# A change to a kernel

A Trainium2 kernel in raw Bass. Each change is traced through the code before it is run; then its result is given, and at the end why.

## The inputs

From the reference program:

~~~python
D_MODEL = 1024
BATCH = 1
SEQ = 1024
DEPTH = 1
CHUNK = 64
LEFT_CHUNKS = 8
BAND = LEFT_CHUNKS + 1
N_MEM = 256
D_MIX = D_MODEL
ATT_HEADS = 8
ATT_HEAD_DIM = 64
D_ATT = ATT_HEADS * ATT_HEAD_DIM
CONV_GROUPS = 8
CONV_GROUP_DIM = 64
D_CONV = CONV_GROUPS * CONV_GROUP_DIM
CONV_W = 3
MAX_REL = 256
N_REL = 2 * MAX_REL + 1
D_IN_PROJ = 3 * D_ATT + 3 * D_CONV
X_HEADS = 4
X_HEAD_DIM = 128
D_X = X_HEADS * X_HEAD_DIM
N_EXPERTS = 32
TOP_K = 4
D_FF = D_MODEL
SWIGLU_LIMIT = 7.0
SWIGLU_ALPHA = 1.702
EXPERT_BLOCK = 128
EPS = 1e-6
NEG_INF = -1e30
kernel_name = "hybrid_chunk_attn_shortconv_memxattn_moe"
_drawn_inputs = setup_inputs
def setup_inputs(seed: int = 0) -> dict:
    key = jax.random.key(seed)
    ks = jax.random.split(key, 26)
    f32 = jnp.float32
    def nrm(k, shape, scale):
        return jax.random.normal(k, shape, f32) * scale
    def gain(k, shape):
        return 1.0 + 0.1 * jax.random.normal(k, shape, f32)
    L = DEPTH
    return {
        "x": nrm(ks[0], (BATCH, SEQ, D_MODEL), 1.0),
        "mem": nrm(ks[1], (BATCH, N_MEM, D_MODEL), 1.0),
        "norm_mix_g": gain(ks[2], (L, D_MODEL)),
        "w_in": nrm(ks[3], (L, D_MODEL, D_IN_PROJ), D_MODEL ** -0.5),
        "q_norm_g": gain(ks[4], (L, ATT_HEAD_DIM)),
        "k_norm_g": gain(ks[5], (L, ATT_HEAD_DIM)),
        "rel_bias": nrm(ks[6], (L, ATT_HEADS, N_REL), 0.5),
        "conv_w": nrm(ks[7], (L, CONV_W, D_CONV), 0.5),
        "out_norm_a_g": gain(ks[8], (L, D_ATT)),
        "out_norm_b_g": gain(ks[9], (L, D_CONV)),
        "w_out": nrm(ks[10], (L, D_MIX, D_MODEL), D_MIX ** -0.5),
        "norm_xattn_g": gain(ks[11], (L, D_MODEL)),
        "norm_mem_g": gain(ks[12], (L, D_MODEL)),
        "w_xq": nrm(ks[13], (L, D_MODEL, D_X), D_MODEL ** -0.5),
        "w_xkv": nrm(ks[14], (L, D_MODEL, 2 * D_X), D_MODEL ** -0.5),
        "xq_norm_g": gain(ks[15], (L, X_HEAD_DIM)),
        "xk_norm_g": gain(ks[16], (L, X_HEAD_DIM)),
        "w_xo": nrm(ks[17], (L, D_X, D_MODEL), D_X ** -0.5),
        "norm_ffn_g": gain(ks[18], (L, D_MODEL)),
        "w_router": nrm(ks[19], (L, D_MODEL, N_EXPERTS), D_MODEL ** -0.5),
        "b_router": nrm(ks[20], (L, N_EXPERTS), 0.01),
        "w_gate_up": nrm(ks[21], (L, N_EXPERTS, D_MODEL, 2 * D_FF), D_MODEL ** -0.5),
        "b_gate_up": nrm(ks[22], (L, N_EXPERTS, 2 * D_FF), 0.02),
        "w_down": nrm(ks[23], (L, N_EXPERTS, D_FF, D_MODEL), D_FF ** -0.5),
        "b_down": nrm(ks[24], (L, N_EXPERTS, D_MODEL), 0.02),
    }
def setup_inputs(seed=0):
    import zlib
    import numpy as np
    out = dict(_drawn_inputs(seed))
    spreads = {}
    factors = {'b_gate_up': 6.836, 'b_down': 7.877}
    for name, (base, spread) in spreads.items():
        noise = np.random.default_rng([zlib.crc32(name.encode()), seed]).standard_normal(out[name].shape)
        drawn = base * np.exp(spread * noise) if base else spread * noise
        out[name] = __import__('jax').numpy.asarray(drawn.astype(out[name].dtype))
    for name, factor in factors.items():
        out[name] = (out[name] * factor).astype(out[name].dtype)
    return out
~~~

## The kernel

This version passes the check below. Parts that the changes do not touch are left out, as marked.

~~~python
from contextlib import ExitStack
import numpy as np
import concourse.bass as bass
import concourse.mybir as mybir
from concourse.alu_op_type import AluOpType as ALU
ACT = mybir.ActivationFunctionType
F32 = mybir.dt.float32
I32 = mybir.dt.int32
U32 = mybir.dt.uint32
AX_X = mybir.AxisListType.X
P = 128
D = 1024
KD = D // P
SEQ = 1024
TILES = SEQ // P
CHUNK = 64
HEADS, HEAD = 8, 64
PAIRS = HEADS // 2
D_ATT = HEADS * HEAD
CONV = 512
CS = CONV // P
CONV_W = 3
N_IN = 3 * D_ATT + 3 * CONV
BAND_TILES = 5
WINDOW = BAND_TILES * P
MAX_REL = 256
N_REL = 2 * MAX_REL + 1
MEM = 256
MT = MEM // P
XH, XD = 4, 128
D_X = XH * XD
E = 32
TOPK = 4
FF = 1024
FS = FF // P
LIMIT, ALPHA = 7.0, 1.702
EPS = 1e-6
NEG = -1e30
UNIT = 256
UB = UNIT // P
# ... lines 41 to 44 left out
        self.nc, self.at = nc, base
# ... lines 46 to 55 left out
def lay_out(nc):
    m = Buffers()
    s = Map(nc, (nc.sbuf_base + 31) // 32 * 32)
    m.ident = s.put("ident", [P, P])
    m.ones = s.put("ones", [P, P])
    m.before = s.put("before", [P, P])
    m.g_mix = s.put("g_mix", [P, KD])
    m.g_x = s.put("g_x", [P, KD])
    m.g_ffn = s.put("g_ffn", [P, KD])
    m.g_mem = s.put("g_mem", [P, KD])
    m.g_q = s.put("g_q", [P, 1])
    m.g_k = s.put("g_k", [P, 1])
    m.g_xq = s.put("g_xq", [P, 1])
    m.g_xk = s.put("g_xk", [P, 1])
    m.g_a = s.put("g_a", [P, CS])
    m.g_b = s.put("g_b", [P, CS])
    m.conv_w = s.put("conv_w_sb", [P, CONV_W, CS])
    m.seen = s.put("seen", [P, E])
    m.small_end = s.at
    m.kxT = s.put("kxT", [P, XH, MEM])
    m.vx = s.put("vx", [P, MT, D_X])
# ... lines 77 to 82 left out
    m.w_in = s.put("w_in_sb", [P, KD, N_IN])
    m.xin = [s.put(f"xin{b}", [P, D]) for b in range(2)]
    m.hT = [s.put(f"hT{b}", [P, KD, P]) for b in range(2)]
    own = s.at
    m.qn = s.put("qn", [P, D])
# ... lines 88 to 93 left out
    m.sqk = s.put("sqk", [P, D])
    m.ss = s.put("ss", [P, 2, 1])
    m.ssqk = s.put("ssqk", [P, 16])
    m.ext = s.put("ext", [HEADS, WINDOW + P])
    m.empty = s.put("empty", [P, E * SEQ // P, 2], I32)
    m.w_xkv = s.put("w_xkv_sb", [P, KD, 2 * D_X], at=keep)
# ... lines 100 to 105 stand in the diff
    vp = psum("a_v", [P, 512])
    cvp = psum("a_cv", [P, 2, 512])
# ... lines 108 to 120 stand in the diff
    cv_mm = [sem(f"cv_mm{c}") for c in range(CS)]
    cg_a = [sem(f"cg_a{c}") for c in range(CS)]
    cv_y = [sem(f"cv_y{c}") for c in range(CS)]
    cv_free = [sem(f"cv_free{c}") for c in range(CS)]
    sqb_a, sb_mm, bms_v, brs_a = sem("sqb_a"), sem("sb_mm"), sem("bms_v"), sem("brs_a")
# ... lines 126 to 131 stand in the diff
        return ap[bass.ds(t * P, P), :]
    with nc.Block() as block:
        @block.sync
# ... lines 135 to 163 stand in the diff
            nc.gpsimd.memset(m.ones[:], 1.0).then_inc(consts, 1)
            pool.wait_ge(consts, 2)
            nc.gpsimd.affine_select(out=m.ident[:], in_=m.ident[:], compare_op=ALU.not_equal, fill=1.0, base=0,
                                    pattern=[[-1, P]], channel_multiplier=1).then_inc(consts, 1)
            nc.gpsimd.affine_select(out=m.before[:], in_=m.ones[:], compare_op=ALU.is_gt, fill=0.0, base=0,
                                    pattern=[[1, P]], channel_multiplier=-1).then_inc(consts, 1)
            flat = WINDOW + P - 1 - (MAX_REL + P)
            with nc.allow_non_contiguous_dma(reason="eight short rows"):
                pool.dma_start(m.ext[:, flat:], d.rel_rev[:, 0:WINDOW + P - flat]).then_inc(ext_in, 16)
# ... lines 173 to 177 left out
            pool.dma_start(d.slots.rearrange("(p s) c -> p (s c)", p=P),
                           m.empty[:].rearrange("p s c -> p (s c)")).then_inc(slots_out, 16)
# ... lines 180 to 185 stand in the diff
            pool.wait_ge(ext_out, 16)
            pool.wait_ge(slots_out, 16)
        @block.tensor
        def _(pe):
            pe.wait_ge(consts, 4)
            for b in range(MT):
                pe.wait_ge(m_h, b + 1)
                if b:
                    pe.wait_ge(m_hTv, b)
                    pe.wait_ge(m_hTa, b)
                for k in range(KD):
# ... lines 197 to 222 stand in the diff
                last.then_inc(x_tr, 1)
            def convolve(b, c, t1):
# ... lines 225 to 231 left out
            def tile(b, t1, t2, more):
# ... lines 233 to 260 left out
                for j in range(2 * PAIRS):
                    last = nc.tensor.transpose(trp[:, j // PAIRS, (j % PAIRS) * P:(j % PAIRS + 1) * P],
# ... lines 263 to 269 stand in the diff
                    tile(b, count[b], count[b + 1], True)
            for b in range(2):
# ... lines 272 to 279 stand in the diff
                act.wait_ge(ms, t1)
                nc.scalar.activation(m.ss[:, b, :], m.ss[:, b, :], ACT.Sqrt)
                act.drain()
# ... lines 283 to 288 stand in the diff
                last.then_inc(done, 1)
            for b in range(MT):
                norm(b, (mem_in[b], 16), b + 1, m_sq, m_ms, m_h)
# ... lines 292 to 303 stand in the diff
                nc.scalar.copy(m.cg[:, c % 2, :], cvv[:, c % 2, 1, :]).then_inc(cg_a[c], 1)
            def square(c, t1):
                act.wait_ge(cv_y[c], t1)
                ins = nc.scalar.activation(m.sqb[:, c, :], m.ybr[:, c, :], ACT.Square)
                if c == CS - 1:
                    ins.then_inc(sqb_a, 1)
            def tile(b, t, t1, t2, dma1, more):
# ... lines 311 to 323 left out
                nc.scalar.activation(m.sqk[:], qkp[:], ACT.Square).then_inc(qksq_a, 1)
                act.wait_ge(qkms_v, t1)
                nc.scalar.activation(m.ssqk[:], m.ssqk[:], ACT.Sqrt).then_inc(qkrs_a, 1)
                act.wait_ge(bms_v, t1)
                nc.scalar.activation(m.rb[:], m.rb[:], ACT.Sqrt).then_inc(brs_a, 1)
                act.wait_ge(v_mm, t1)
                nc.scalar.copy(m.v[:, t, :], vp[:]).then_inc(v_a, 1)
                act.wait_ge(qk_tr, t1)
                nc.scalar.activation(m.kT[:, :, bass.ds(t * P, P)], trp[:, 1, :].rearrange("p (h t) -> p h t", h=PAIRS),
                                     ACT.Copy, scale=m.g_k[:]).then_inc(kT_a, 1)
# ... lines 334 to 342 left out
        @block.vector
        def _(dve):
# ... lines 345 to 351 stand in the diff
                return nc.vector.reciprocal(ap, ap)
            def norm(b, t1, sq, ms):
                dve.wait_ge(sq, t1)
                rstd2(m.ss[:, b, :], D).then_inc(ms, 1)
            def copy_out(b, gain, tr, t1, done):
                dve.wait_ge(tr, t1)
                for k in range(KD // 2):
# ... lines 359 to 364 stand in the diff
                norm(b, b + 1, m_sq, m_ms)
# ... lines 366 to 379 stand in the diff
                nc.vector.tensor_tensor(u[:, 2:P + 2], cvv[:, c % 2, 2, :], m.cg[:, c % 2, :], ALU.mult)
                dve.drain()
                nc.vector.tensor_scalar(m.ct[:], u[:, 2:P + 2], m.conv_w[:, 2, c:c + 1], None, ALU.mult)
# ... lines 383 to 387 left out
                nc.vector.tensor_tensor(m.ybr[:, c, :], cvv[:, c % 2, 0, :], m.ct[:], ALU.mult).then_inc(cv_y[c], 1)
                nc.vector.tensor_copy(u[:, 0:2], u[:, P:P + 2]).then_inc(cv_free[c], 1)
                dve.drain()
            def tile(b, t, t1, t2, more):
# ... lines 392 to 402 left out
                rstd2(m.ssqk[:], HEAD).then_inc(qkms_v, 1)
# ... lines 404 to 408 left out
                nc.vector.tensor_tensor(m.qn[:].rearrange("p (h e) -> p h e", h=16),
                                        qkp[:].rearrange("p a (h e) -> p (a h) e", e=HEAD),
                                        m.ssqk[:].unsqueeze(2).to_broadcast([P, 16, HEAD]), ALU.mult).then_inc(qn_v, 1)
# ... lines 412 to 416 left out
                nc.vector.tensor_scalar(m.qT[:, :, bass.ds(t * P, P)], trp[:, 0, :].rearrange("p (h t) -> p h t", h=PAIRS),
                                        m.g_q[:], None, ALU.mult).then_inc(qT_v, 1)
            norm(0, 1, x_sq, x_ms)
            copy_out(0, m.g_mix, x_tr, 1, hT_v)
            with dve.Fori(0, TILES // 2 - 1) as i:
                count = [dve.snap(2 * i + j) for j in (1, 2, 3)]
                for b in range(2):
# ... lines 424 to 430 stand in the diff
         ("project_a", 0, 1), ("turn_p", 1, 0), ("values_x", 0, 2), ("values", 1, 0), ("scores", 3, 0),
# ... lines 432 to 438 stand in the diff
    out, at = [], start
    while at < start + n:
        to = min(start + n, (at // 512 + 1) * 512)
        out.append((at, to))
        at = to
# ... lines 444 to 448 left out
def phase_b(nc, m, d, sem, psum):
# ... lines 450 to 453 left out
    bias = s.put("bias", [P, HEADS, WINDOW])
# ... lines 455 to 461 left out
    s.at = m.own
# ... lines 463 to 467 left out
    xa = m.xin[0]
# ... lines 469 to 474 left out
    half = s.put("half", [P, XH])
# ... lines 476 to 495 left out
    ps, ptp, po = att[:, 0:WINDOW], att[:, 1024:1024 + WINDOW], att[:, 1024 + WINDOW:1024 + WINDOW + P]
# ... lines 497 to 503 stand in the diff
        [sem(f"{n}{h}") for h in range(HEADS)] for n in ("sc_mm", "sc_v", "ex_a", "at_mm", "pt_a", "av_mm", "o_v"))
    qz_v = [sem(f"qz_v{i}") for i in range(2)]
    yb_p, x_in, x2_in = sem("yb_p"), sem("bx_in"), sem("x2_in")
# ... lines 507 to 509 left out
    xq_mm, sqq_a, msq_v, pwq_p, qxn_v, tq_mm, qxT_a = (
        sem(x) for x in ("xq_mm", "sqq_a", "msq_v", "pwq_p", "qxn_v", "tq_mm", "qxT_a"))
    sx_mm, mxx_v, exx_a, px_v, tx_mm, pxT_v, pxT_a, vx_mm, oxT_a = (
        sem(x) for x in ("sx_mm", "mxx_v", "exx_a", "px_v", "tx_mm", "pxT_v", "pxT_a", "vx_mm", "oxT_a"))
    xo_mm, x3_v = ([sem(f"{n}{i}") for i in range(2)] for n in ("xo_mm", "x3_v"))
    sq3_a, ms3_v, pw3_p, h3_a, tr_mm, rT_v, rT_a = (
        sem(x) for x in ("sq3_a", "ms3_v", "pw3_p", "h3_a", "tr_mm", "rT_v", "rT_a"))
    rt_mm, lg_v, top_v, eg_a, mask_v, rk_mm, slot_v, scat = (
        sem(x) for x in ("rt_mm", "lg_v", "top_v", "eg_a", "mask_v", "rk_mm", "slot_v", "scat"))
    x3_out, h3_out = sem("x3_out"), sem("h3_out")
    def after(eng, what, tile, times=1):
        if not tile.first:
            eng.wait_ge(what, tile.m * times)
# ... lines 523 to 537 left out
    def rows(tile):
        return bass.ds(tile.t * P, P)
# ... lines 540 to 550 stand in the diff
            def load_x(i, tile):
                if not tile.first:
# ... lines 553 to 559 stand in the diff
                    sp.wait_ge(pads, 16 * 2 * (PAD // P))
                else:
                    after(sp, x3_out, tile, 16)
                    after(sp, tr_mm, tile)
                    after(sp, h3_a, tile)
                sp.dma_start(xb[:], xa[:]).then_inc(x2_in, 16)
            def project_x(i, tile):
                if i == 1:
                    sp.wait_ge(x3_v[1], tile.n)
                    sp.dma_start(d.out[rows(tile), :], xb[:]).then_inc(x3_out, 16)
            def turn_r(i, tile):
                sp.wait_ge(h3_a, tile.n)
                sp.dma_start(d.h[rows(tile), :], sq).then_inc(h3_out, 16)
# ... lines 573 to 577 left out
        def _(pool):
            nc.gpsimd.memset(qz[:], 0.0).then_inc(zeroed, 1)
            nc.gpsimd.memset(half[:], -0.5).then_inc(consts, 1)
            nc.gpsimd.memset(m.seen[:], 0.0).then_inc(consts, 1)
            nc.gpsimd.iota(eids[:], [[1, E]], base=0, channel_multiplier=0, allow_small_or_imprecise_dtypes=True).then_inc(consts, 1)
            nc.gpsimd.iota(tok[:], [[0, TOPK]], base=0, channel_multiplier=1, allow_small_or_imprecise_dtypes=True).then_inc(consts, 1)
# ... lines 584 to 599 left out
            def norm_q(i, tile):
# ... lines 601 to 605 left out
            def rank(i, tile):
# ... lines 607 to 615 left out
        def _(pe):
            def scores(h, tile):
# ... lines 618 to 628 left out
            def turn_p(h, tile):
# ... lines 630 to 637 left out
            def values(h, tile):
# ... lines 639 to 644 left out
            def turn_a(i, tile):
                pe.wait_ge(ya_v, tile.n)
                for k in range(CS):
                    last = nc.tensor.transpose(ptp[:, k * P:(k + 1) * P], o[:, k * P:(k + 1) * P], m.ident[:])
                last.then_inc(ta_mm, 1)
# ... lines 650 to 657 stand in the diff
            def project_a(c, tile):
# ... lines 659 to 668 left out
            def query(i, tile):
                pe.wait_ge(hT_v, tile.n)
                pe.wait_ge(hT_a, tile.n)
                pe.wait_ge(w_in[1], 16)
# ... lines 673 to 676 left out
            def turn_q(i, tile):
                pe.wait_ge(qxn_v, tile.n)
# ... lines 679 to 688 left out
            def turn_x(i, tile):
                pe.wait_ge(px_v, tile.n)
                for j in range(XH * MT):
                    last = nc.tensor.transpose(Y[:, j * P:(j + 1) * P],
                                               px[:, j // MT, (j % MT) * P:(j % MT + 1) * P], m.ident[:])
                last.then_inc(tx_mm, 1)
# ... lines 695 to 715 left out
            def route(i, tile):
# ... lines 717 to 722 left out
            def rank(i, tile):
# ... lines 724 to 732 left out
        def _(act):
            def scores(h, tile):
# ... lines 735 to 737 left out
            def turn_p(h, tile):
# ... lines 739 to 755 left out
            def query(i, tile):
# ... lines 757 to 763 left out
            def scores_x(i, tile):
                act.wait_ge(mxx_v, tile.n)
                for h in range(XH):
                    last = nc.scalar.activation(px[:, h, :], Y[:, h * MEM:(h + 1) * MEM], ACT.Exp,
                                                bias=nmx[:, h:h + 1], accum_out=rsx[:, h:h + 1])
                last.then_inc(exx_a, 1)
            def turn_x(i, tile):
                act.wait_ge(tx_mm, tile.n)
                nc.scalar.copy(pxT[:, 4:8, :], Y[:, 512:1024].rearrange("p (j t) -> p j t", j=4)).then_inc(pxT_a, 1)
# ... lines 773 to 775 left out
            def turn_r(i, tile):
# ... lines 777 to 781 left out
                nc.scalar.activation(sq, xb[:], ACT.Square, accum_out=ssr).then_inc(sq3_a, 1)
                act.wait_ge(pw3_p, tile.n)
                nc.scalar.activation(sq, xb[:], ACT.Copy, scale=pw[:, 2:3]).then_inc(h3_a, 1)
            def route(i, tile):
# ... lines 786 to 792 left out
        def _(dve):
            def mean(ap, n):
                return nc.vector.tensor_scalar(ap, ap, 1.0 / n, EPS, ALU.mult, ALU.add)
            def stage(i, tile):
                after(dve, sc_mm[4 * i + 3], tile)
                for odd in range(2):
                    at = slice(odd * HEAD, (odd + 1) * HEAD)
                    last = nc.vector.tensor_copy(
                        qz[at, 4 * i:4 * i + 4].rearrange("p (j two) t -> p j two t", two=2)[:, :, odd, :],
                        m.qT[at, 2 * i:2 * i + 2, rows(tile)])
# ... lines 803 to 808 stand in the diff
                    after(dve, at_mm[HEADS - 2 + h], tile)
                dve.sem_inc(met_v, 1)
                nc.vector.tensor_tensor_reduce(p[h % 2][:, 0:tile.bands * P], ps[:, 0:tile.bands * P],
                                               bias[:, h, WINDOW - tile.bands * P:], 1.0, -3e38, ALU.add, ALU.max,
                                               nm[:, h:h + 1])
                dve.drain()
                nc.vector.tensor_scalar(nm[:, h:h + 1], nm[:, h:h + 1], -1.0, None, ALU.mult).then_inc(sc_v[h], 1)
            def values(h, tile):
# ... lines 817 to 822 left out
                nc.vector.tensor_scalar(o[:, h * HEAD:(h + 1) * HEAD], po[:, (h % 2) * HEAD:(h % 2 + 1) * HEAD],
                                        rs[:, h:h + 1], None, ALU.mult).then_inc(o_v[h], 1)
            def norm_a(i, tile):
                dve.wait_ge(sqa_a, tile.n)
                mean(ssa, D_ATT).then_inc(msa_v, 1)
            def scale_a(i, tile):
                dve.wait_ge(pwa_p, tile.n)
                nc.vector.tensor_scalar(o[:], o[:], pw[:, 0:1], None, ALU.mult).then_inc(ya_v, 1)
# ... lines 831 to 845 left out
            def norm_q(i, tile):
# ... lines 847 to 858 left out
            def scores_x(i, tile):
# ... lines 860 to 862 left out
                nc.vector.tensor_scalar(nmx, nmx, -1.0, None, ALU.mult).then_inc(mxx_v, 1)
# ... lines 864 to 870 left out
            def turn_x(i, tile):
                dve.wait_ge(tx_mm, tile.n)
                nc.vector.tensor_copy(pxT[:, 0:4, :], Y[:, 0:512].rearrange("p (j t) -> p j t", j=4)).then_inc(pxT_v, 1)
# ... lines 874 to 878 left out
            def turn_r(i, tile):
                dve.wait_ge(tr_mm, tile.n)
                for k in range(KD // 2):
                    last = nc.vector.tensor_scalar(pxT[:, k, :], Y[:, k * P:(k + 1) * P], m.g_ffn[:, k:k + 1], None, ALU.mult)
                last.then_inc(rT_v, 1)
                dve.wait_ge(sq3_a, tile.n)
# ... lines 885 to 890 stand in the diff
                nc.vector.max(top[:], lg)
                dve.drain()
                nc.vector.tensor_scalar(gsum[:, 0:1], top[:, 0:1], -1.0, None, ALU.mult).then_inc(top_v, 1)
# ... lines 894 to 900 left out
                nc.vector.reduce_sum(mask[:], oneh[:].rearrange("p k e -> p e k"), AX_X).then_inc(mask_v, 1)
            def rank(i, tile):
# ... lines 903 to 912 left out
                nc.vector.reduce_sum(slotf[:], ohp, AX_X)
                nc.vector.tensor_scalar(tok[:], tok[:], float(P), None, ALU.add)
                dve.drain()
# ... lines 916 to 928 stand in the diff
                      "turn_r": turn_r, "route": route, "rank": rank})
SLOT_COLS = 512
GU_SLOTS = 2 * FF // SLOT_COLS
SLOTS = GU_SLOTS + D // SLOT_COLS
WIDTHS = (128, 144, 160, 176, 192, 208, 224, 240, 256)
FIELDS = 4
def phase_c(nc, m, d, sem, psum):
# ... lines 936 to 955 left out
    one = s.put("one", [P, E])
# ... lines 957 to 966 left out
    trp = psum("c_tr", [P, 2, 512])
    yp = psum("c_y", [P, 2, 512])
    raw_in, consts, cnt_mm, tab_v, tab_out, tab_in, nint_v = (
        sem(x) for x in ("raw_in", "c_consts", "cnt_mm", "tab_v", "tab_out", "tab_in", "nint_v"))
    braw_mm, bias_v, clear_v = sem("braw_mm"), sem("bias_v"), sem("clear_v")
    w_in = [sem(f"c_w{i}") for i in range(SLOTS)]
    idx_in, cur_p, xg_in = sem("idx_in"), sem("cur_p"), [sem(f"xg_in{b}") for b in range(UB)]
    x_tr, xT_c = [sem(f"x_tr{i}") for i in range(4)], [sem(f"xT_c{i}") for i in range(4)]
    gu_mm, g_v, sg_a, l_v, a_v = ([sem(f"{n}{j}") for j in range(FS)] for n in ("gu_mm", "g_v", "sg_a", "l_v", "a_v"))
    dn_mm, yT_a = ([sem(f"{n}{i}") for i in range(KD)] for n in ("dn_mm", "yT_a"))
    y_tr, y_v = ([sem(f"{n}{i}") for i in range(2 * UB)] for n in ("y_tr", "y_v"))
# ... lines 978 to 984 left out
    def width_of(eng, unit):
        return load(eng, unit * FIELDS + 3, len(WIDTHS) - 1)
    with nc.Block() as block:
        @block.sync
        def _(sp):
            rows = d.b_gate_up.rearrange("e (j c) -> (e j) c", j=FS)
            sp.dma_start(rawg[:], rows.rearrange("(r p) c -> p r c", p=P)).then_inc(raw_in, 16)
            rows = d.b_down.rearrange("e (j c) -> (e j) c", j=KD)
            sp.dma_start(rawd[:], rows.rearrange("(r p) c -> p r c", p=P)).then_inc(raw_in, 16)
            def weights(i, e):
                if i < GU_SLOTS:
                    src = d.w_gate_up[e, :, i * SLOT_COLS:(i + 1) * SLOT_COLS]
                else:
                    src = d.w_down[e, :, (i - GU_SLOTS) * SLOT_COLS:(i - GU_SLOTS + 1) * SLOT_COLS]
# ... lines 999 to 1004 stand in the diff
            sp.dma_start(tab[:], d.units.rearrange("(a u) f -> a (u f)", a=1)).then_inc(tab_in, 16)
# ... lines 1006 to 1013 left out
        def _(pool):
            nc.gpsimd.iota(row[:], [[0, 1]], base=0, channel_multiplier=1, allow_small_or_imprecise_dtypes=True).then_inc(consts, 1)
            nc.gpsimd.iota(ef[:], [[1, E]], base=0, channel_multiplier=0, allow_small_or_imprecise_dtypes=True).then_inc(consts, 1)
            nc.gpsimd.memset(one[:], 1.0).then_inc(consts, 1)
            def slots_of(first, u1):
                pool.dma_start(idx[:], d.slots[bass.ds(first, UNIT), :].rearrange("(b p) c -> p b c", p=P)).then_inc(idx_in, 16)
                pool.wait_ge(idx_in, 16 * u1)
                pool.sem_inc(met_p, 1)
            def gather(b, n=P):
                pool.indirect_dma_start(xg[0:n, b, :], None, d.h[:],
                                        bass.IndirectOffsetOnAxis(ap=idx[0:n, b, 0:1], axis=0)).then_inc(xg_in[b], 16)
# ... lines 1025 to 1031 left out
            with pool.Fori(0, count) as u:
# ... lines 1033 to 1045 left out
                pool.sem_inc(met_p, 1)
# ... lines 1047 to 1053 left out
                pool.wait_ge(scat, 16 * UB * u1)
            pool.wait_ge(xg_in[0], 16 * count + 16)
            pool.wait_ge(xg_in[1], 16 * count + 16)
        @block.tensor
        def _(pe):
# ... lines 1059 to 1061 left out
            for r in range(2):
                nc.tensor.transpose(gup[:, 0, r * P:(r + 1) * P], rawg[:, r, 0:2 * P:2], m.ident[:])
                nc.tensor.transpose(gup[:, 1, r * P:(r + 1) * P], rawg[:, r, 1:2 * P:2], m.ident[:])
# ... lines 1065 to 1083 stand in the diff
            def gate_up(n, u1, w1):
                for j in range(FS):
                    i, c = j * 2 * P // SLOT_COLS, j * 2 * P % SLOT_COLS
                    if c == 0:
                        pe.wait_ge(w_in[i], w1)
# ... lines 1089 to 1096 left out
            def down(n, u1, w1, slices):
                for i in slices:
# ... lines 1099 to 1111 stand in the diff
            def unit(n, u1, w1, next_one):
                gate_up(n, u1, w1)
                pe.wait_ge(xg_in[0], next_one[1])
                turn_x(0, u1)
                turn_x(1, u1)
# ... lines 1117 to 1141 stand in the diff
                half = len(some) // 2
                with pe.If(width < some[half][0]):
                    by_width(width, some[:half], body)
                with pe.Else():
                    by_width(width, some[half:], body)
            for q in range(2 * UB):
                pe.wait_ge(xg_in[q // 2], 16)
                if q >= 2:
                    pe.wait_ge(xT_c[q - 2], 1)
                turn_x(q, 1)
            count = n_units(pe)
# ... lines 1153 to 1162 stand in the diff
                act.wait_ge(x_tr[q], u1)
                for k in range(4):
                    last = nc.scalar.activation(xT[:, 4 + k, (q // 2) * P:(q // 2 + 1) * P], trp[:, 1, k * P:(k + 1) * P],
# ... lines 1166 to 1170 left out
            with act.Fori(0, count) as u:
# ... lines 1172 to 1176 left out
                u2 = act.snap(u + 2)
                copy_x(1, u2)
                for i in range(KD):
                    act.wait_ge(dn_mm[i], u1)
                    nc.scalar.activation(yT[:, i, :], gup[:, i % 4, 0:UNIT], ACT.Identity,
                                         bias=bd[:, bass.ds(e * KD + i, 1)]).then_inc(yT_a[i], 1)
                copy_x(3, u2)
        @block.vector
        def _(dve):
# ... lines 1186 to 1198 left out
            expert, before, many, first, width = (tcol[:, i:i + 1] for i in range(5))
# ... lines 1200 to 1250 left out
            with dve.Fori(0, count) as u:
# ... lines 1252 to 1264 left out
                u2 = dve.snap(u + 2)
# ... lines 1266 to 1276 left out
        def sem(name):
            sems.append(nc.alloc_semaphore(name))
            return sems[-1]
# ... lines 1280 to 1290 left out
    for name, value in inputs.items():
# ... lines 1292 to 1303 left out
~~~

## The check

Each version is built for the chip and then run in the instruction-level simulator with its race detector on. The run must end, and the outputs must be finite and agree with the reference within bounds. A version can fail by a data race, a semaphore race, a deadlock, NaN or inf, wrong values, a read of memory that it has not written, or a refusal by the build. The simulator fills memory that was never written with NaN and refuses most reads of bytes that still belong to an earlier tile.

## Change 1, to the kernel above

~~~diff
--- before.py
+++ after.py
@@ -100,6 +100,8 @@
     m.keep, m.wide, m.own, m.s = keep, wide, own, s
     assert s.at <= nc.sbuf_usable_end, (s.at, nc.sbuf_usable_end)
     return m
+N_GAINS = 8 + 4 + CONV_W
+IN_PARTS = ((3 * D_ATT, N_IN), (0, 2 * D_ATT), (2 * D_ATT, 3 * D_ATT))
 def phase_a(nc, m, d, sem, psum):
     trp = psum("a_tr", [P, 2, 512])
     qkp = psum("a_qk", [P, 2, 512])
@@ -108,13 +110,13 @@
     sbp = psum("a_sb", [P, 512])
     consts = sem("a_consts")
     gains = sem("a_gains")
-    wxkv_in = sem("a_wxkv_in")
-    win_in = sem("a_win_in")
+    wxkv_in = [sem(f"a_wxkv_in{i}") for i in range(2)]
+    win_in = [sem(f"a_win_in{i}") for i in range(3)]
     mem_in = [sem(f"a_mem_in{b}") for b in range(2)]
     m_sq, m_ms, m_h, m_tr = sem("m_sq"), sem("m_ms"), sem("m_h"), sem("m_tr")
     m_hTv, m_hTa = sem("m_hTv"), sem("m_hTa")
     m_kv, m_ksq, m_kms, m_krs, m_kn, m_ktr = (sem("m_" + x) for x in ("kv", "ksq", "kms", "krs", "kn", "ktr"))
-    m_kT, m_v = sem("m_kT"), sem("m_v")
+    m_kT, m_v, m_vv = sem("m_kT"), sem("m_v"), sem("m_vv")
     x_in = [sem(f"a_x_in{b}") for b in range(2)]
     x_sq, x_ms, x_h, x_tr = sem("x_sq"), sem("x_ms"), sem("x_h"), sem("x_tr")
     hT_v, hT_a = sem("hT_v"), sem("hT_a")
@@ -126,6 +128,8 @@
     qk_mm, qksq_a, qkms_v, qkrs_a, qn_v = (sem(x) for x in ("qk_mm", "qksq_a", "qkms_v", "qkrs_a", "qn_v"))
     v_mm, v_a, qk_tr, qT_v, kT_a = (sem(x) for x in ("v_mm", "v_a", "qk_tr", "qT_v", "kT_a"))
     ext_in, ext_sb, ext_out, slots_out = sem("ext_in"), sem("ext_sb"), sem("ext_out"), sem("slots_out")
+    kvp = [(qkp[:, 0, :], qkp[:, 1, :]), (vp[:], sbp[:])]
+    kn = [m.qn[:, 0:D_X], m.qn[:, D_X:2 * D_X]]
     xm = m.hT
     cvv = cvp[:, :, 0:3 * P].rearrange("p b (j t) -> p b j t", j=3)
     def rows(ap, t):
@@ -135,29 +139,20 @@
         def _(sp):
             for b in range(2):
                 sp.dma_start(m.xin[b][:], d.mem[b * P:(b + 1) * P, :]).then_inc(mem_in[b], 16)
-            with nc.allow_non_contiguous_dma(reason="gains, one value to a partition"):
-                for tile, src in ((m.g_mem, d.norm_mem_g), (m.g_mix, d.norm_mix_g), (m.g_x, d.norm_xattn_g),
-                                  (m.g_ffn, d.norm_ffn_g), (m.g_a, d.out_norm_a_g), (m.g_b, d.out_norm_b_g),
-                                  (m.g_xq, d.xq_norm_g), (m.g_xk, d.xk_norm_g)):
-                    sp.dma_start(tile[:], src.rearrange("(k p) -> p k", p=P)).then_inc(gains, 16)
-                for h in range(2):
-                    at = slice(h * HEAD, (h + 1) * HEAD)
-                    sp.dma_start(m.g_q[at, :], d.q_norm_g.rearrange("(p a) -> p a", a=1)).then_inc(gains, 16)
-                    sp.dma_start(m.g_k[at, :], d.k_norm_g.rearrange("(p a) -> p a", a=1)).then_inc(gains, 16)
-                for j in range(CONV_W):
-                    sp.dma_start(m.conv_w[:, j, :], d.conv_w[j].rearrange("(c p) -> p c", p=P)).then_inc(gains, 16)
-            n_gains = 8 + 4 + CONV_W
-            sp.dma_start(m.w_xkv[:], d.w_xkv.rearrange("(k p) n -> p k n", p=P)).then_inc(wxkv_in, 16)
-            sp.dma_start(m.w_in[:], d.w_in.rearrange("(k p) n -> p k n", p=P)).then_inc(win_in, 16)
-            sp.wait_ge(m_tr, 2)
-            for b in range(2):
-                sp.dma_start(m.xin[b][:], rows(d.x, b)).then_inc(x_in[b], 16)
+            for half in range(2):
+                at = slice(half * D_X, (half + 1) * D_X)
+                sp.dma_start(m.w_xkv[:, :, at], d.w_xkv[:, at].rearrange("(k p) n -> p k n", p=P)).then_inc(wxkv_in[half], 16)
+            for i, (a, b) in enumerate(IN_PARTS):
+                sp.dma_start(m.w_in[:, :, a:b], d.w_in[:, a:b].rearrange("(k p) n -> p k n", p=P)).then_inc(win_in[i], 16)
+                if i == 0:
+                    sp.wait_ge(m_tr, 2)
+                    for b in range(2):
+                        sp.dma_start(m.xin[b][:], rows(d.x, b)).then_inc(x_in[b], 16)
             with sp.Fori(0, TILES // 2 - 1) as i:
                 for b in range(2):
                     seen = sp.snap(2 * i + (b + 1))
                     sp.wait_ge(x_tr, seen)
                     sp.dma_start(m.xin[b][:], rows(d.x, 2 * i + (b + 2))).then_inc(x_in[b], 16)
-            m.n_gains = 16 * n_gains
         @block.gpsimd
         def _(pool):
             nc.gpsimd.memset(m.ident[:], 0.0).then_inc(consts, 1)
@@ -180,6 +175,7 @@
             pool.wait_ge(ext_in, 16)
             nc.gpsimd.tensor_copy(m.ext[:, 0:flat], m.ext[:, flat:flat + 1].to_broadcast([HEADS, flat])).then_inc(ext_sb, 1)
             pool.wait_ge(ext_sb, 3)
+            pool.wait_ge(win_in[2], 16)
             pool.dma_start(bass.AP(tensor=d.band.tensor, offset=0,
                                    ap=[[WINDOW + P, HEADS], [HEADS * (WINDOW + P) + 1, P], [1, WINDOW + P]]),
                            m.ext[:].unsqueeze(1).to_broadcast([HEADS, P, WINDOW + P])).then_inc(ext_out, 16)
@@ -197,26 +193,28 @@
                     last = nc.tensor.transpose(trp[:, k // 4, (k % 4) * P:(k % 4 + 1) * P],
                                                m.xin[b][:, k * P:(k + 1) * P], m.ident[:])
                 last.then_inc(m_tr, 1)
-            pe.wait_ge(wxkv_in, 16)
-            for b in range(MT):
-                pe.wait_ge(m_hTv, b + 1)
-                pe.wait_ge(m_hTa, b + 1)
-                if b:
-                    pe.wait_ge(m_kn, b)
-                    pe.wait_ge(m_v, b)
-                for half in range(2):
-                    for k in range(KD):
-                        last = nc.tensor.matmul(qkp[:, half, :], xm[b][:, k, :],
-                                                m.w_xkv[:, k, half * D_X:(half + 1) * D_X],
-                                                start=(k == 0), stop=(k == KD - 1))
-                last.then_inc(m_kv, 1)
+            def mem_product(b, half):
+                for k in range(KD):
+                    last = nc.tensor.matmul(kvp[b][half], xm[b][:, k, :], m.w_xkv[:, k, half * D_X:(half + 1) * D_X],
+                                            start=(k == 0), stop=(k == KD - 1))
+                last.then_inc(m_vv if half else m_kv, 1)
+            def turn_keys(b):
                 pe.wait_ge(m_kn, b + 1)
                 for h in range(XH):
-                    last = nc.tensor.transpose(trp[:, 0, h * P:(h + 1) * P], m.qn[:, h * XD:(h + 1) * XD], m.ident[:])
+                    last = nc.tensor.transpose(trp[:, b, h * P:(h + 1) * P], kn[b][:, h * XD:(h + 1) * XD], m.ident[:])
                 last.then_inc(m_ktr, 1)
-                pe.wait_ge(m_kT, b + 1)
+            pe.wait_ge(m_hTv, MT)
+            pe.wait_ge(m_hTa, MT)
+            for half in range(2):
+                pe.wait_ge(wxkv_in[half], 16)
+                for b in range(MT):
+                    mem_product(b, half)
+            for b in range(MT):
+                turn_keys(b)
             def transpose_x(b, t1):
                 pe.wait_ge(x_h, t1)
+                if isinstance(t1, int) and t1 == 1:
+                    pe.wait_ge(m_kT, MT)
                 for k in range(KD):
                     last = nc.tensor.transpose(trp[:, k // 4, (k % 4) * P:(k % 4 + 1) * P],
                                                m.xin[b][:, k * P:(k + 1) * P], m.ident[:])
@@ -263,7 +261,8 @@
                                                m.qn[:, j * P:(j + 1) * P], m.ident[:])
                 last.then_inc(qk_tr, 1)
             transpose_x(0, 1)
-            pe.wait_ge(win_in, 16)
+            for part in win_in:
+                pe.wait_ge(part, 16)
             with pe.Fori(0, TILES // 2 - 1) as i:
                 count = [pe.snap(2 * i + j) for j in (1, 2, 3)]
                 for b in range(2):
@@ -272,8 +271,18 @@
                 tile(b, TILES - 1 + b, TILES + b, b == 0)
         @block.scalar
         def _(act):
+            with nc.allow_non_contiguous_dma(reason="gains, one value to a partition"):
+                for tile, src in ((m.g_mem, d.norm_mem_g), (m.g_mix, d.norm_mix_g), (m.g_x, d.norm_xattn_g),
+                                  (m.g_ffn, d.norm_ffn_g), (m.g_a, d.out_norm_a_g), (m.g_b, d.out_norm_b_g),
+                                  (m.g_xq, d.xq_norm_g), (m.g_xk, d.xk_norm_g)):
+                    act.dma_start(tile[:], src.rearrange("(k p) -> p k", p=P)).then_inc(gains, 16)
+                for h in range(2):
+                    at = slice(h * HEAD, (h + 1) * HEAD)
+                    act.dma_start(m.g_q[at, :], d.q_norm_g.rearrange("(p a) -> p a", a=1)).then_inc(gains, 16)
+                    act.dma_start(m.g_k[at, :], d.k_norm_g.rearrange("(p a) -> p a", a=1)).then_inc(gains, 16)
+                for j in range(CONV_W):
+                    act.dma_start(m.conv_w[:, j, :], d.conv_w[j].rearrange("(c p) -> p c", p=P)).then_inc(gains, 16)
             act.sem_inc(kT_a, 1)
-            act.wait_ge(gains, m.n_gains)
             def norm(b, landed, t1, sq, ms, h):
                 act.wait_ge(*landed)
                 nc.scalar.activation(m.sqk[:], m.xin[b][:], ACT.Square, accum_out=m.ss[:, b, :]).then_inc(sq, 1)
@@ -283,6 +292,8 @@
                 nc.scalar.activation(m.xin[b][:], m.xin[b][:], ACT.Copy, scale=m.ss[:, b, :]).then_inc(h, 1)
             def copy_out(b, gain, tr, t1, done):
                 act.wait_ge(tr, t1)
+                if gain is m.g_mem:
+                    act.wait_ge(gains, 16 * N_GAINS)
                 for k in range(KD // 2, KD):
                     last = nc.scalar.activation(m.hT[b][:, k, :], trp[:, 1, (k % 4) * P:(k % 4 + 1) * P], ACT.Copy,
                                                 scale=gain[:, k:k + 1])
@@ -292,12 +303,17 @@
                 copy_out(b, m.g_mem, m_tr, b + 1, m_hTa)
             for b in range(MT):
                 act.wait_ge(m_kv, b + 1)
-                nc.scalar.activation(m.sqk[:, 0:D_X], qkp[:, 0, :], ACT.Square).then_inc(m_ksq, 1)
-                nc.scalar.copy(m.vx[:, b, :], qkp[:, 1, :]).then_inc(m_v, 1)
+                nc.scalar.activation(m.sqk[:, b * D_X:(b + 1) * D_X], kvp[b][0], ACT.Square).then_inc(m_ksq, 1)
+            for b in range(MT):
                 act.wait_ge(m_kms, b + 1)
-                nc.scalar.activation(m.ssqk[:, 0:XH], m.ssqk[:, 0:XH], ACT.Sqrt).then_inc(m_krs, 1)
+                ss = m.ssqk[:, b * XH:(b + 1) * XH]
+                nc.scalar.activation(ss, ss, ACT.Sqrt).then_inc(m_krs, 1)
+            for b in range(MT):
+                act.wait_ge(m_vv, b + 1)
+                nc.scalar.copy(m.vx[:, b, :], kvp[b][1]).then_inc(m_v, 1)
+            for b in range(MT):
                 act.wait_ge(m_ktr, b + 1)
-                nc.scalar.activation(m.kxT[:, :, b * P:(b + 1) * P], trp[:, 0, :].rearrange("p (h t) -> p h t", h=XH),
+                nc.scalar.activation(m.kxT[:, :, b * P:(b + 1) * P], trp[:, b, :].rearrange("p (h t) -> p h t", h=XH),
                                      ACT.Copy, scale=m.g_xk[:]).then_inc(m_kT, 1)
             def gate_copy(c, t1):
                 act.wait_ge(cv_mm[c], t1)
@@ -345,7 +361,6 @@
             nc.vector.memset(m.u[:, :, 0:CONV_W - 1], 0.0).then_inc(qT_v, 1)
             for c in (2, 3):
                 dve.sem_inc(cv_free[c], 1)
-            dve.wait_ge(gains, m.n_gains)
             def rstd2(ap, n):
                 nc.vector.tensor_scalar(ap, ap, 1.0 / n, EPS, ALU.mult, ALU.add)
                 dve.drain()
@@ -359,6 +374,7 @@
                     last = nc.vector.tensor_scalar(m.hT[b][:, k, :], trp[:, 0, k * P:(k + 1) * P], gain[:, k:k + 1],
                                                    None, ALU.mult)
                 last.then_inc(done, 1)
+            dve.wait_ge(gains, 16 * N_GAINS)
             nc.vector.tensor_scalar(m.g_q[:], m.g_q[:], HEAD ** -0.5, None, ALU.mult)
             nc.vector.tensor_scalar(m.g_xq[:], m.g_xq[:], XD ** -0.5, None, ALU.mult)
             for b in range(MT):
@@ -366,14 +382,16 @@
                 copy_out(b, m.g_mem, m_tr, b + 1, m_hTv)
             for b in range(MT):
                 dve.wait_ge(m_ksq, b + 1)
-                nc.vector.reduce_sum(m.ssqk[:, 0:XH], m.sqk[:, 0:D_X].rearrange("p (h e) -> p h e", h=XH), AX_X)
-                dve.drain()
-                rstd2(m.ssqk[:, 0:XH], XD).then_inc(m_kms, 1)
+                ss = m.ssqk[:, b * XH:(b + 1) * XH]
+                nc.vector.reduce_sum(ss, m.sqk[:, b * D_X:(b + 1) * D_X].rearrange("p (h e) -> p h e", h=XH), AX_X)
+                dve.drain()
+                rstd2(ss, XD).then_inc(m_kms, 1)
+            for b in range(MT):
+                ss = m.ssqk[:, b * XH:(b + 1) * XH]
                 dve.wait_ge(m_krs, b + 1)
-                nc.vector.tensor_tensor(m.qn[:, 0:D_X].rearrange("p (h e) -> p h e", h=XH),
-                                        qkp[:, 0, :].rearrange("p (h e) -> p h e", h=XH),
-                                        m.ssqk[:, 0:XH].unsqueeze(2).to_broadcast([P, XH, XD]),
-                                        ALU.mult).then_inc(m_kn, 1)
+                nc.vector.tensor_tensor(kn[b].rearrange("p (h e) -> p h e", h=XH),
+                                        kvp[b][0].rearrange("p (h e) -> p h e", h=XH),
+                                        ss.unsqueeze(2).to_broadcast([P, XH, XD]), ALU.mult).then_inc(m_kn, 1)
             def conv(c, t1):
                 dve.wait_ge(cg_a[c], t1)
                 u = m.u[:, c, :]
@@ -424,7 +442,7 @@
                     tile(b, 2 * i + b, count[b], count[b + 1], True)
             for b in range(2):
                 tile(b, TILES - 2 + b, TILES - 1 + b, TILES + b, b == 0)
-ORDER = [("stage", 0, 0), ("turn_p", 6, 1), ("rank", 0, 3), ("values", 6, 1),
+ORDER = [("stage", 0, 0), ("values", 6, 1), ("rank", 0, 3),
          ("scores", 0, 0), ("stage", 1, 0), ("project_b", 0, 1), ("turn_q", 0, 2), ("turn_p", 7, 1), ("scores", 1, 0),
          ("values", 7, 1), ("scores_x", 0, 2), ("norm_a", 0, 1), ("turn_p", 0, 0), ("project_b", 1, 1),
          ("scale_a", 0, 1), ("weigh_x", 0, 2), ("values", 0, 0), ("scores", 2, 0), ("turn_a", 0, 1), ("turn_x", 0, 2),
@@ -432,7 +450,8 @@
          ("project_a", 1, 1), ("convolved", 0, 0), ("turn_p", 2, 0), ("project_x", 0, 2), ("values", 2, 0),
          ("scores", 4, 0), ("turn_h", 0, 1), ("turn_p", 3, 0), ("project_x", 1, 2), ("values", 3, 0), ("scores", 5, 0),
          ("query", 0, 1), ("turn_p", 4, 0), ("turn_r", 0, 2), ("values", 4, 0), ("scores", 6, 0),
-         ("query", 1, 1), ("turn_p", 5, 0), ("route", 0, 2), ("values", 5, 0), ("norm_q", 0, 1), ("scores", 7, 0)]
+         ("query", 1, 1), ("turn_p", 5, 0), ("route", 0, 2), ("values", 5, 0), ("turn_p", 6, 0), ("norm_q", 0, 1),
+         ("scores", 7, 0)]
 LAGS = 3
 STEADY = BAND_TILES
 def spans(start, n):
@@ -497,7 +516,9 @@
     X = psum("b_x", [P, 1024])
     Y = psum("b_y", [P, 1024])
     w_in = [sem(f"b_w{i}") for i in range(3)]
-    bias_in, consts, b_small = sem("b_bias"), sem("b_consts"), sem("b_small")
+    near = WINDOW - 2 * P
+    bias_in = [sem(f"b_bias{i}") for i in range(2)]
+    consts, b_small = sem("b_consts"), sem("b_small")
     zeroed, pads = sem("b_zeroed"), sem("b_pads")
     met_v, met_p = sem("b_met_v"), sem("b_met_p")
     sc_mm, sc_v, ex_a, at_mm, pt_a, av_mm, o_v = (
@@ -540,11 +561,11 @@
     with nc.Block() as block:
         @block.sync
         def _(sp):
-            near = WINDOW - 2 * P
-            for at in (slice(near, WINDOW), slice(0, near)):
+            for i, at in enumerate((slice(near, WINDOW), slice(0, near))):
                 src = bass.AP(tensor=d.band.tensor, offset=P - 1 + at.start,
                               ap=[[HEADS * (WINDOW + P), P], [WINDOW + P, HEADS], [1, at.stop - at.start]])
-                sp.dma_start(bias[:, :, at], src).then_inc(bias_in, 16)
+                sp.dma_start(bias[:, :, at], src).then_inc(bias_in[i], 16)
+            sp.dma_start(xa[:], d.x[0:P, :]).then_inc(x_in, 16)
             sp.dma_start(w_out[:], d.w_out.rearrange("(k p) n -> p k n", p=P)).then_inc(w_in[0], 16)
             sp.dma_start(w_xq[:], d.w_xq.rearrange("(k p) n -> p k n", p=P)).then_inc(w_in[1], 16)
             sp.dma_start(w_xo[:], d.w_xo.rearrange("(k p) n -> p k n", p=P)).then_inc(w_in[2], 16)
@@ -553,7 +574,7 @@
                     sp.wait_ge(x2_in, tile.m * 16)
                     sp.wait_ge(th_mm, tile.m)
                     sp.wait_ge(sq2_a, tile.m)
-                sp.dma_start(xa[:], d.x[rows(tile), :]).then_inc(x_in, 16)
+                    sp.dma_start(xa[:], d.x[rows(tile), :]).then_inc(x_in, 16)
             def carry(i, tile):
                 sp.wait_ge(x2_v[1], tile.n)
                 if tile.first:
@@ -650,8 +671,7 @@
             def project_b(c, tile):
                 pe.wait_ge(yb_p, tile.n)
                 pe.wait_ge(w_in[0], 16)
-                if c:
-                    after(pe, qxT_a, tile)
+                after(pe, qxT_a if c else qxn_v, tile)
                 for k in range(CS):
                     nc.tensor.matmul(X[:, c * 512:(c + 1) * 512], ybs[:, k, :], w_out[:, CS + k, c * 512:(c + 1) * 512],
                                      start=(k == 0), stop=False)
@@ -803,6 +823,10 @@
                 last.then_inc(qz_v[i], 1)
             def scores(h, tile):
                 dve.wait_ge(sc_mm[h], tile.n)
+                if isinstance(tile.t, int) and tile.t == 2 and h == 0:
+                    dve.wait_ge(bias_in[1], 16)
+                    nc.vector.memset(bias[CHUNK:P, :, 0:CHUNK], NEG)
+                    dve.drain()
                 if h >= 2:
                     dve.wait_ge(at_mm[h - 2], tile.n)
                 else:
@@ -885,6 +909,7 @@
                 mean(ssr, D).then_inc(ms3_v, 1)
             def route(i, tile):
                 dve.wait_ge(rt_mm, tile.n)
+                dve.wait_ge(b_small, 32)
                 dve.wait_ge(pw3_p, tile.n)
                 nc.vector.scalar_tensor_tensor(lg, Y[:, 0:E], pw[:, 2:3], b_r[:], ALU.mult, ALU.add)
                 dve.drain()
@@ -916,13 +941,11 @@
                 nc.vector.scalar_tensor_tensor(slotf[:], topf[:], float(SEQ), slotf[:], ALU.mult, ALU.add)
                 dve.drain()
                 nc.vector.tensor_copy(sloti[:], slotf[:]).then_inc(slot_v, 1)
-            dve.wait_ge(bias_in, 32)
+            dve.wait_ge(bias_in[0], 16)
             nc.vector.memset(bias[0:CHUNK, :, WINDOW - CHUNK:], NEG)
-            nc.vector.memset(bias[CHUNK:P, :, 0:CHUNK], NEG)
             dve.drain()
             dve.wait_ge(zeroed, 2)
             dve.wait_ge(consts, 4)
-            dve.wait_ge(b_small, 32)
             run(dve, {"stage": stage, "scores": scores, "values": values, "norm_a": norm_a, "scale_a": scale_a,
                       "turn_a": turn_a, "project_a": project_a, "turn_h": turn_h, "norm_q": norm_q,
                       "scores_x": scores_x, "weigh_x": weigh_x, "turn_x": turn_x, "project_x": project_x,
@@ -999,6 +1022,9 @@
                 sp.dma_start(w[i][:], src.rearrange("(k p) n -> p k n", p=P)).then_inc(w_in[i], 16)
             for i in range(SLOTS):
                 weights(i, 0)
+                if i == 0:
+                    for b in range(UB):
+                        sp.wait_ge(xg_in[b], 16)
             sp.wait_ge(tab_v, 1)
             sp.dma_start(d.units[:], tint[:]).then_inc(tab_out, 16)
             sp.wait_ge(tab_out, 16)
@@ -1065,19 +1091,19 @@
                 last = nc.tensor.transpose(gup[:, 2, r * P:(r + 1) * P], rawd[:, r, :], m.ident[:])
             last.then_inc(braw_mm, 1)
             pe.wait_ge(bias_v, 1)
-            def turn_x(q, u1):
-                for k in range(4):
+            def turn_x(q, u1, n=4):
+                for k in range(n):
                     last = nc.tensor.transpose(trp[:, q % 2, k * P:(k + 1) * P],
                                                xg[:, q // 2, ((q % 2) * 4 + k) * P:((q % 2) * 4 + k + 1) * P], m.ident[:])
                 last.then_inc(x_tr[q], 1)
-            def turn_y(q, u1):
+            def turn_y(q, u1, n=4):
                 if q % 2:
                     pe.wait_ge(yT_a[7], u1)
                 else:
                     pe.wait_ge(yT_a[3], u1)
                 if q >= 2:
                     pe.wait_ge(y_v[q - 2], u1)
-                for i in range(4):
+                for i in range(n):
                     last = nc.tensor.transpose(yp[:, q % 2, i * P:(i + 1) * P],
                                                yT[:, (q % 2) * 4 + i, (q // 2) * P:(q // 2 + 1) * P], m.ident[:])
                 last.then_inc(y_tr[q], 1)
@@ -1099,13 +1125,13 @@
                     s_, c = GU_SLOTS + i * P // SLOT_COLS, i * P % SLOT_COLS
                     if c == 0:
                         pe.wait_ge(w_in[s_], w1)
-                    if i == 0:
-                        pe.wait_ge(a_v[FS - 1], u1)
                     if i < 4:
                         pe.wait_ge(l_v[4 + i], u1)
                     else:
                         pe.wait_ge(yT_a[i - 4], u1)
                     for k in range(FS):
+                        if i == 0 and k in (0, FS - 2, FS - 1):
+                            pe.wait_ge(a_v[k or FS - 3], u1)
                         last = nc.tensor.matmul(gup[:, i % 4, 0:n], w[s_][:, k, c:c + P], aT[:, k, 0:n],
                                                 start=(k == 0), stop=(k == FS - 1))
                     last.then_inc(dn_mm[i], 1)
@@ -1117,25 +1143,19 @@
                 down(n, u1, w1, range(6))
                 turn_y(0, u1)
                 down(n, u1, w1, range(6, 7))
-                if n > P:
-                    turn_y(2, u1)
-                else:
-                    pe.sem_inc(y_tr[2], 1)
+                turn_y(2, u1, 4 if n > P else 1)
                 down(n, u1, w1, range(7, 8))
                 pe.wait_ge(xg_in[1], next_one[1])
                 pe.wait_ge(xT_c[0], next_one[0])
                 pe.wait_ge(xT_c[1], next_one[0])
-                with pe.If(next_one[2] == 0):
-                    pe.sem_inc(x_tr[2], 1)
-                    pe.sem_inc(x_tr[3], 1)
+                with pe.If(width_of(pe, u1) == 0):
+                    turn_x(2, u1, 1)
+                    turn_x(3, u1, 1)
                 with pe.Else():
                     turn_x(2, u1)
                     turn_x(3, u1)
                 turn_y(1, u1)
-                if n > P:
-                    turn_y(3, u1)
-                else:
-                    pe.sem_inc(y_tr[3], 1)
+                turn_y(3, u1, 4 if n > P else 1)
             def by_width(width, some, body):
                 if len(some) == 1:
                     return body(some[0][1])
@@ -1153,10 +1173,10 @@
             with pe.Fori(0, count) as u:
                 u1, u2 = pe.snap(u + 1), pe.snap(u + 2)
                 w1, w2 = pe.snap(16 * u + 16), pe.snap(16 * u + 32)
-                width, next_width = width_of(pe, u), width_of(pe, u1)
+                width = width_of(pe, u)
                 for q in range(2 * UB):
                     pe.wait_ge(xT_c[q], u1)
-                by_width(width, list(enumerate(WIDTHS)), lambda n: unit(n, u1, w1, (u2, w2, next_width)))
+                by_width(width, list(enumerate(WIDTHS)), lambda n: unit(n, u1, w1, (u2, w2)))
         @block.scalar
         def _(act):
             def copy_x(q, u1):
~~~

### Trace

1. Hunks in order.
- `N_GAINS`, `IN_PARTS` are added.
- `wxkv_in` becomes two semaphores and `win_in` three; `m_vv` is new.
- `kvp` adds `vp` and `sbp` as product banks; `kn` halves `m.qn`.
- SP: gain loads leave, weight loads split, x loads move behind part 0.
- Pool: waits on `win_in[2]` before the band DMA.
- PE, ACT, DVE: memory phase is regrouped; `trp[:, b]`, `m.sqk` and `m.ssqk` are split by b; gains waits move.
- `ORDER`: `turn_p` 6 goes from lag 1 to lag 0.
- Phase B: `bias_in` splits, the first `xa` load moves up, `project_b` gains a wait, the second bias memset and the `b_small` wait move.
- Phase C: SP waits on `xg_in` after slot 0; `down` splits its `a_v` wait; `turn_x`/`turn_y` of one block replace `sem_inc`; the next width is loaded in the unit.

2. Gains. 8+4+3 = 15 DMAs give 240 = 16 * `N_GAINS`. ACT issues all before any wait of its own. DVE waits for 240 before scaling `m.g_q`; ACT waits in `copy_out` when `gain is m.g_mem`, which precedes every other gain use on ACT. The `norm` calls before it use no gain. `m.n_gains` has no remaining printed reader. Closed.

3. Weight columns. `IN_PARTS` is (1536,3072), (0,1024), (1024,1536): all 3072 once. In SP, `b` is rebound by the inner loop only after the part's DMA used it. `wait_ge(m_tr, 2)` needs mem loads, ACT and DVE norms, and gains; none needs parts 1 or 2. PE waits on both `wxkv_in` halves and on all three `win_in`. Pool's extra wait on `win_in[2]` stands on a DMA that SP does issue, so it ends.

4. Product banks. PE order: (b0,h0) `qkp[:,0]`, (b1,h0) `vp`, (b0,h1) `qkp[:,1]`, (b1,h1) `sbp`. Each is [P,512] fp32, one 2 KiB bank, with its own `start`. `m_kv` goes 1, 2 and `m_vv` 1, 2, both from in-order matmuls. ACT squares `kvp[b][0]` after `m_kv >= b+1`; DVE reads that bank only after `m_krs >= b+1`, which follows `m_ksq`. ACT copies `kvp[b][1]`, another bank. The Trainium skill's PSUM page makes a collision a matter of bank and quadrant, and no bank here has two engines at once. Are the banks free before tile work? PE waits `m_kn` (DVE done), and `transpose_x(0, 1)` waits `m_kT >= 2`; ACT is FIFO and its `m_v` copies stand before both `m_kT` activations. Closed.

5. `trp`. PE waits `m_hTv` and `m_hTa` for 2 before products, so both `trp` banks are read out. `turn_keys(0)` writes bank 0, `turn_keys(1)` bank 1, while ACT may read bank 0: separate. `transpose_x` overwrites both after `m_kT` 2.

6. SBUF scratch. `m.sqk[:, b*512:...]` fits D=1024; `m.ssqk[:, 4b:4b+4]` fits 16. DVE for b=1 writes columns 4..7 while ACT roots 0..3. DVE drains between reduce and `rstd2`, and `rstd2` drains inside. `kn[1]` is `qn[:,512:1024]`. Later writes of `m.qn` follow `qk_mm`, which PE issues after both `turn_keys`. `m.hT` is rewritten only after `x_tr`, behind the products in PE order. The next ACT norm writes `m.sqk` after `m_ktr` 2, hence after DVE's reads.

7. `ORDER`. At step s the sequence becomes `values 5`, `turn_p 6`, `norm_q`, `scores 7`, then at s+1 `stage 0`, `values 6`. `scores 6` of the same tile stands earlier, so the exponentials exist. Can PE block ACT? ACT's `scores 6` also precedes `turn_p 6`; no cycle. `p[0]` is rewritten by head 0 of the next tile behind `at_mm[6]`. `ps` ends at column 640 (banks 0,1) and `ptp` starts at 1024 (bank 2). The last tile's `values 6` still comes one step later. The relative order of `ptp` writers is unchanged. `turn_p`'s own lines are left out.

8. `project_b(0)`. Its new wait is `after(pe, qxn_v, tile)`. At step s it handles tile s-1 with count s-1 for earlier tiles; DVE's `norm_q` for tile s-2 stood at the end of step s-1, giving that count if it increments once per tile, as `turn_q`'s `tile.n` wait demands. No cycle, and X's first half is protected.

9. Bias. `near` = 384. Tile 0 reads columns 512:640, tile 1 reads 384:640: both inside `bias_in[0]`. Tile 2 reads from 256, and its head 0 waits `bias_in[1]`, memsets and drains first. Is `tile.t` an int there? `STEADY` is 5, so tile 2 at lag 0 falls in an early step, which the int test suits; the `run` and tile lines are left out. Columns 0:64 are first read at five bands, tile 4.

10. Other phase B moves. The first `xa` DMA now precedes weights; `load_x` issues only for later tiles, so `x_in` still rises 16 per tile. `xa` is `m.xin[0]`, and phase A's block is over. DVE waits `b_small` 32 before `b_r` is read in `route`. Might PE's `route` operand have leaned on DVE's early wait? Lines 717 to 722 are left out; nothing printed shows that.

11. Phase C SP wait. SP sends `w[0]`, then waits `xg_in[b] >= 16`. The table DMA follows, so a first gather needing `tab_in` would hang. PE's printed order waits `xg_in` 16 and turns x before `count = n_units(pe)`, and SP preloads expert 0 without the table, so the first unit can begin at row 0. Pool lines 1025 to 1031 are left out; no cycle is shown.

12. `down`. For i=0: k=0 waits `a_v[5]`, k=6 `a_v[6]`, k=7 `a_v[7]`, as `k or FS - 3` gives 5, 6, 7. In-order production covers aT 0..5. Bank 0 is released by `l_v[4]`; later slices come after `a_v[7]`. Closed.

13. One-block turns. At n=128, `turn_y(2, u1, 1)` reads `yT[:,0,128:256]`, which ACT fills from `gup[:, i % 4, 0:UNIT]` whatever the width; it waits `yT_a[3]` and `y_v[0]`, as the wide path does. `turn_y(3)` reads `yT[:,4,128:256]` after `yT_a[7]` and `y_v[1]`. `turn_x(2, u1, 1)` reads `xg[:,1,0:128]` after `xg_in[1]` at w2, and that buffer was gathered in the preamble; it writes `trp[:,0]` after `xT_c[0]` at u2, and `turn_x(3)` writes `trp[:,1]` after `xT_c[1]`. Semaphore counts stay one per unit, now posted by finishing transposes instead of sequencer increments. `width_of(pe, u1)` indexes the same table entry as the removed `next_width`.

14. Forecast. The riskiest new access is the reuse of `vp` and `sbp` for memory products, closed by `pe.wait_ge(m_kT, MT)` with `m_kn`. Residual risk lies in left-out lines: the first gather and the router's `b_small` dependence. No printed line fails, so the version should pass.

Verdict before the run: it passes the check (chance of passing: 80 in 100).

### Result

The version passed the check.

## Why change 1 passed

A near version failed with a data race:

~~~text
PsumBankConflict: PSUM bank conflict (core 0): DVE READ(b_x) and the earlier PE WRITE(b_x) both use PSUM bank 4, partitions 0-31, and nothing orders them: the earlier instruction is PE instruction #2298 and engine DVE is only synchronized with PE instructions through #2280.
Prior Instruction I-3152 :  PE Matmult out=[dt.float32@b_x_set:[[1024, 128], [1, 512]]] in=[dt.float32@w_out_sb_1556_set+7168:[[8192, 128], [1, 512]], dt.float32@ybs_1565_set+384:[[512, 128], [1, 128]]] start_tensor_calc=False stop_tensor_calc=False tile_size=(128, 128) tile_position=(0, 0) 
[cut]
~~~

From that version to this one:

~~~diff
--- before.py
+++ after.py
@@ -672,6 +672,5 @@
                 pe.wait_ge(yb_p, tile.n)
                 pe.wait_ge(w_in[0], 16)
-                if c:
-                    after(pe, qxT_a, tile)
+                after(pe, qxT_a if c else qxn_v, tile)
                 for k in range(CS):
                     nc.tensor.matmul(X[:, c * 512:(c + 1) * 512], ybs[:, k, :], w_out[:, CS + k, c * 512:(c + 1) * 512],
@@ -1132,6 +1131,6 @@
                         pe.wait_ge(yT_a[i - 4], u1)
                     for k in range(FS):
-                        if i == 0 and k >= FS - 2:
-                            pe.wait_ge(a_v[k], u1)
+                        if i == 0 and k in (0, FS - 2, FS - 1):
+                            pe.wait_ge(a_v[k or FS - 3], u1)
                         last = nc.tensor.matmul(gup[:, i % 4, 0:n], w[s_][:, k, c:c + P], aT[:, k, 0:n],
                                                 start=(k == 0), stop=(k == FS - 1))
~~~

The easiest place to break was `X`, the PSUM tensor `b_x`. At step s, `project_b(0)` writes its first half for tile s-1, while DVE's `norm_q` for tile s-2 stands at the end of step s-1.

The near version waited only for `c` = 1. Its message names a PE write with `w_out` offset 7168 = 7 × 1024 and `ybs` offset 384 = 3 × 128. That is `project_b` with k = 3, c = 0. A DVE read in the same bank 4 had no order with it: the write is PE #2298, and DVE knew PE only through #2280. The read is likely `norm_q`, whose lines are left out. The passing version's `after(pe, qxT_a if c else qxn_v, tile)` holds PE back.

The passing kernel before the change had no such wait. There `turn_p` 6 followed `scores` 7, which on DVE follows `norm_q`; through ACT's order and `sc_v[7]` this likely ordered PE's `values` 6, and so `project_b`. Moving `turn_p` 6 ahead of `norm_q` removes that chain.

The deciding rule, from the message and from the Trainium skill's PSUM page, is that two engines must not use one bank and quadrant unordered. The chip was not run.

The trace in hindsight. The forecast was right. Step 8 decided it: for tile s-1 the wait asks for s-1 counts, which tiles 0 to s-2 supply, and `norm_q` of tile s-2 is queued earlier. Step 7 did not note which ordering the move of `turn_p` 6 took away, and step 14 ranked `vp` and `sbp` above this access. Steps 7 to 11 rested partly on left-out lines. For the simulator, the result settles the doubts on `b_small`, the first gather and deadlock.

To carry over. When an order table moves one stage past another, list the waits that followed indirectly from the old position, and check that each reuse of a PSUM bank still has a wait, its own or an indirect one, that covers the last reader, also in the closing steps where some stages no longer run.
